# A change to a kernel

A Trainium2 kernel in Tile. Each change is traced through the code before it is run; then its result is given, and at the end why.

## The inputs

From the reference program:

~~~python
D_MODEL = 1024
BATCH = 1
SEQ = 256
DEPTH = 2
DEC_BATCH = 8
DEC_SEQ = 8
PAST_LEN = 2048
PAGE_SIZE = 128
N_META = 16
GLA_HEADS = 4
GLA_DK = D_MODEL // 2 // GLA_HEADS
GLA_DV = D_MODEL // GLA_HEADS
GLA_KEY = GLA_HEADS * GLA_DK
GLA_VAL = GLA_HEADS * GLA_DV
GATE_RANK = 16
GATE_TAU = 16.0
CHUNK = 64
CONV_CH = D_MODEL
CONV_WIDTH = 31
D_FF = 2816
EPS = 1e-6
SPLITS = (GLA_KEY, GLA_KEY, GLA_VAL, GLA_VAL, GATE_RANK, 2 * CONV_CH, D_MODEL, D_MODEL)
D_IN = GLA_KEY * 2 + GLA_VAL * 2 + GATE_RANK + 2 * CONV_CH + 2 * D_MODEL
kernel_name = "gla_conformer_conv_macaron_decode_step"
_first_inputs = setup_inputs
_narrow_inputs = setup_inputs
~~~

The reference program's inputs, by name, type and shape:

~~~text
x_prompt: float32 [1, 256, 1024]
x_sample: float32 [8, 8, 1024]
state_gla: float32 [2, 8, 4, 128, 256]
cache_conv: float32 [2, 8, 30, 1024]
meta_tokens: float32 [16, 1024]
norm_ffn1: float32 [2, 1024]
w_ffn1_gate: float32 [2, 1024, 2816]
w_ffn1_up: float32 [2, 1024, 2816]
w_ffn1_down: float32 [2, 2816, 1024]
norm_mix: float32 [2, 1024]
w_in: float32 [2, 1024, 7184]
w_decay_up: float32 [2, 16, 512]
b_decay: float32 [2, 512]
gla_norm: float32 [2, 1024]
w_dw: float32 [2, 31, 1024]
b_dw: float32 [2, 1024]
conv_norm: float32 [2, 1024]
w_pw: float32 [2, 1024, 1024]
w_out: float32 [2, 1024, 1024]
norm_ffn2: float32 [2, 1024]
w_ffn2_gate: float32 [2, 1024, 2816]
w_ffn2_up: float32 [2, 1024, 2816]
w_ffn2_down: float32 [2, 2816, 1024]
norm_final: float32 [1024]
~~~

## The kernel

This version passes the check below.

~~~python
from contextlib import ExitStack
import numpy as np
import concourse.bass as bass
import concourse.tile as tile
from concourse import mybir
from concourse._compat import with_exitstack
F32 = mybir.dt.float32
F32R = mybir.dt.float32r
U32 = mybir.dt.uint32
AF = mybir.ActivationFunctionType
ALU = mybir.AluOpType
D = 1024
KB = D // 128
DEPTH = 2
META = 16
SEQ = 256
NS = 8
LS = 8
NSAMP = NS * LS
T = SEQ + NSAMP + META
TY = SEQ + NSAMP
TP = 384
PROMPT = META + SEQ
FF = 2816
FB = FF // 128
HEADS = 4
DK = 128
DV = 256
RANK = 16
TAPS = 31
HIST = TAPS - 1
EPS = 1e-6
TAU = 16.0
UP = HIST + PROMPT
US = HIST + LS
UW = UP + NS * US
CHUNK = 128
HALF = CHUNK // 2
NCH = SEQ // CHUNK
O_Q, O_K, O_V, O_G, O_LR = 0, 512, 1024, 2048, 3072
O_A = O_LR + RANK
O_GA = O_A + D
O_MA = O_GA + D
O_MB = O_MA + D
V_F1, V_MIX, V_GLA, V_CN, V_F2, V_BDW = 0, 16, 32, 48, 64, 80
V_FIN = 96
V_DW = 104
NV = V_DW + DEPTH * KB * TAPS
C_ID = 0
C_SEQ = 128
C_PLACE = C_SEQ + NS
TAIL = NSAMP + META
N_CUM = 2 * CHUNK + 2 * TAIL
NC_CONST = C_PLACE + NSAMP
V_WIDTH = (352, 344, 344)
V_OFF = (0, 336, 680)
def weight_plan():
    plan = []
    for l in range(DEPTH):
        plan += [("gu", l, 1, i) for i in range(2 * FB)]
        plan += [("dn", l, 1, i) for i in range(4 * KB)]
        plan += [("glu", l, 0, i) for i in range(6)]
        plan += [("v", l, O_V, i) for i in range(12)]
        plan += [("glu", l, 0, i) for i in range(6, 2 * KB)]
        plan += [("in", l, O_Q, i) for i in range(4)]
        plan += [("in", l, O_K, i) for i in range(4)]
        plan += [("in", l, O_G, i) for i in range(8)]
        plan += [("in", l, O_MA, i) for i in range(8)]
        plan += [("in", l, O_MB, i) for i in range(8)]
        plan += [("pw", l, 0, i) for i in range(8)]
        plan += [("out", l, 0, i) for i in range(8)]
        plan += [("gu", l, 2, i) for i in range(2 * FB)]
        plan += [("dn", l, 2, i) for i in range(4 * KB)]
    return plan
DN_CUT = (0, 6, 11, 17, 22)
def piece_shape(kind, i):
    if kind == "dn":
        return DN_CUT[i % 4 + 1] - DN_CUT[i % 4], 128
    if kind == "v":
        return KB // 4, V_WIDTH[i // 4]
    return KB, 128
class Clocked:
    def __init__(self, eng, add):
        self.eng = eng
        self.add = add
    def __getattr__(self, name):
        fn = getattr(self.eng, name)
        def call(*args, **kw):
            out = kw["out"] if "out" in kw else args[0]
            n = 1
            for x in out.shape[1:]:
                n *= x
            self.add(n * {"reciprocal": 6.25}.get(name, 1.04) + 110.0)
            return fn(*args, **kw)
        return call
@with_exitstack
def trunk_kernel(ctx, tc, wts, x_in, vecs, consts, cumw, masks, wdecay, cache, state,
                 y_out, sp_out, ss_out, u_out):
    nc = tc.nc
    PE, ACT, POOL, SP = nc.tensor, nc.scalar, nc.gpsimd, nc.sync
    clock = {"pe": 0.0, "dve": 0.0}
    def dve_time(t):
        clock["dve"] += t
    DVE = Clocked(nc.vector, dve_time)
    def mm(out, a, b, start, stop, lanes=1):
        n = 1
        for x in b.shape[1:]:
            n *= x
        clock["pe"] += (n / 2.4 + 2.5) * (4 if b.dtype == F32 else 1) / lanes
        PE.matmul(out, a, b, start=start, stop=stop)
    cst = ctx.enter_context(tc.tile_pool(name="cst", bufs=1))
    wpool = ctx.enter_context(tc.tile_pool(name="wts", bufs=2))
    tmp = ctx.enter_context(tc.tile_pool(name="tmp", bufs=2))
    psum = ctx.enter_context(tc.tile_pool(name="psum", bufs=4, space=bass.MemoryType.PSUM))
    h = cst.tile([128, KB, T], F32, name="h")
    xh = cst.tile([128, KB, TP], F32R, name="xh")
    xl = cst.tile([128, KB, TP], F32R, name="xl")
    u = cst.tile([128, KB, UW], F32, name="u")
    vec = cst.tile([128, NV], F32, name="vec")
    con = cst.tile([128, NC_CONST], F32, name="con")
    msk = cst.tile([128, 3 * 128], U32, name="msk")
    ones_d = cst.tile([128, 128], F32, name="ones_d")
    ones_v = cst.tile([128, 128], F32, name="ones_v")
    eps = cst.tile([128, 1], F32, name="eps")
    one = cst.tile([128, 1], F32, name="one")
    scratch = cst.tile([128, 1], F32, name="scratch")
    probs = [cst.tile([128, 3, 128], F32, name=f"probs{i}") for i in range(2)]
    ident = con[:, C_ID:C_ID + 128]
    seqm = con[:, C_SEQ:C_SEQ + NS]
    place = con[:, C_PLACE:C_PLACE + NSAMP]
    def vcol(base, l, b, n=KB):
        return vec[:, base + l * n + b:base + l * n + b + 1]
    def bank(name, tag="mm", bufs=4):
        return psum.tile([128, 512], F32, tag=tag, name=name, bufs=bufs)
    def row(name, bufs=2, dt=F32):
        return tmp.tile([128, T], dt, tag=name, name=name, bufs=bufs)
    def grp(g):
        return slice(g * 128, (g + 1) * 128)
    class Weights:
        RAW = 4
        SPLIT = 5
        LEAD = 3
        def __init__(self):
            self.plan = weight_plan()
            self.raw = {}
            self.hl = {}
            self.loaded = 0
            self.split_to = 0
            self.at = -1
            self.off = [0]
            for kind, _, _, i in self.plan:
                nk, nw = piece_shape(kind, i)
                self.off.append(self.off[-1] + 128 * nk * nw)
        def load(self, upto):
            while self.loaded <= min(upto, len(self.plan) - 1):
                i = self.loaded
                nk, nw = piece_shape(self.plan[i][0], self.plan[i][3])
                t = wpool.tile([128, 1024], F32, tag="raw", name=f"raw{i}", bufs=self.RAW)
                src = wts[self.off[i]:self.off[i + 1]].rearrange("(p c) -> p c", p=128)
                for cs in self.parts(i, nk * nw):
                    SP.dma_start(t[:, cs], src[:, cs])
                self.raw[i] = t
                self.loaded += 1
        def parts(self, i, n):
            return (slice(0, n // 2), slice(n // 2, n)) if i == 0 else (slice(0, n),)
        def split(self, upto):
            while self.split_to <= min(upto, len(self.plan) - 1):
                i = self.split_to
                kind, _, off, piece = self.plan[i]
                nk, nw = piece_shape(kind, piece)
                self.load(i)
                raw = self.raw.pop(i)[:, :nk * nw]
                wh = wpool.tile([128, 1024], F32R, tag="wh", name=f"wh{i}", bufs=self.SPLIT)
                wl = wpool.tile([128, 1024], F32R, tag="wl", name=f"wl{i}", bufs=self.SPLIT)
                late = kind in ("gu", "dn", "out") or (kind == "pw" and piece < 3) or (off == O_MB and piece > 5)
                eng = DVE if late else POOL
                for cs in self.parts(i, nk * nw):
                    ACT.copy(wh[:, cs], raw[:, cs])
                    eng.tensor_tensor(out=wl[:, cs], in0=raw[:, cs], in1=wh[:, cs].bitcast(F32), op=ALU.subtract)
                self.hl[i] = [t[:, :nk * nw].rearrange("p (k c) -> p k c", k=nk) for t in (wh, wl)]
                self.split_to += 1
        def use(self, kind):
            self.at += 1
            i = self.at
            assert self.plan[i][0] == kind, (self.plan[i], kind)
            self.split(i + self.LEAD)
            self.load(self.split_to + self.RAW - 1)
            return self.hl.pop(i)
    W = Weights()
    tasks = []
    filler = [None]
    def fill():
        clock["dve"] = max(clock["dve"], clock["pe"])
        while filler[0] is not None and clock["dve"] < clock["pe"] + 1000.0:
            before = clock["dve"]
            if next(filler[0], 0) == 0:
                filler[0] = None
            if clock["dve"] == before:
                break
    due = []
    now = [0]
    def later(ticks, fn):
        due.append((now[0] + ticks, fn))
    def settle(all_of_it=False):
        for item in sorted(due, key=lambda x: x[0]):
            if all_of_it or item[0] <= now[0]:
                due.remove(item)
                item[1]()
    def tick():
        now[0] += 1
        settle()
        task = tasks.pop(0) if tasks else None
        if task is not None:
            task()
        fill()
    def mm3(out, w, a, k, start, stop, n, wk=None):
        wk = k if wk is None else wk
        wh, wl = w[0][:, wk], w[1][:, wk]
        ah, al = a[0][:, k, 0:n], a[1][:, k, 0:n]
        mm(out[:, 0:n], wh, ah, start, False)
        mm(out[:, 0:n], wh, al, False, False)
        mm(out[:, 0:n], wl, ah, False, stop)
    X = (xh, xl)
    def proj(out, w, a, n=T):
        for k in range(KB):
            mm3(out, w, a, k, k == 0, k == KB - 1, n)
            tick()
    def proj_pair(o0, o1, w0, w1, a, n=T, ready=KB - 1):
        for o, w in ((o0, w0), (o1, w1)):
            for k in range(ready):
                mm3(o, w, a, k, k == 0, False, n)
        for k in range(ready, KB):
            for o, w in ((o0, w0), (o1, w1)):
                mm3(o, w, a, k, False, k == KB - 1, n)
    class Norm:
        def __init__(self):
            self.sum = None
            self.last = None
        def add(self, src, n=T, eng=POOL):
            if self.sum is None:
                self.sum = tmp.tile([128, TP], F32, tag="ssum", name="ssum", bufs=2)
                POOL.memset(self.sum[:, n:TP], 0.0)
                ACT.activation(self.sum[:, 0:n], src, AF.Square)
            else:
                sq = row("sq", bufs=2)
                ACT.activation(sq[:, 0:n], src, AF.Square)
                eng.tensor_tensor(out=self.sum[:, 0:n], in0=self.sum[:, 0:n], in1=sq[:, 0:n], op=ALU.add)
        def rstd(self, ones, n=T):
            return self.inverse(self.mean_sqrt(ones, n), n)
        def add_last(self, src, n=T):
            self.last = row("sq", bufs=2)
            ACT.activation(self.last[:, 0:n], src, AF.Square)
        def mean_sqrt(self, ones, n=T):
            ps = bank("nrm", "aux", 2)
            mm(ps[:, 0:n], ones, self.sum[:, 0:n], True, self.last is None)
            if self.last is not None:
                mm(ps[:, 0:n], ones, self.last[:, 0:n], False, True)
            sd = row("sd", bufs=1)
            ACT.activation(sd[:, 0:n], ps[:, 0:n], AF.Sqrt, bias=eps)
            return sd
        def inverse(self, sd, n=T):
            r = row("rstd", bufs=2)
            DVE.reciprocal(r[:, 0:n], sd[:, 0:n])
            return r
    def emit_x(b, gcol, norm, n=T, add=True):
        src = h[:, b, 0:n]
        ACT.activation(xh[:, b, 0:n], src, AF.Identity, scale=gcol)
        DVE.scalar_tensor_tensor(out=xl[:, b, 0:n], in0=src, scalar=gcol, in1=xh[:, b, 0:n].bitcast(F32),
                                 op0=ALU.mult, op1=ALU.subtract)
        if add:
            norm.add(src, n)
    def ffn(norm, next_block, n=T, ready=KB - 1, aside=None):
        rstd = None
        with tc.tile_pool(name="ffn", bufs=1, reuse_waits="tile") as fp:
            ah = fp.tile([128, FB, T], F32R, name="act_hi")
            al = fp.tile([128, FB, T], F32R, name="act_lo")
            for j in range(FB):
                pg = bank("pg", *(("mm", 4), ("cv", 1))[j % 3 == 2])
                pu = bank("pu", *(("mm", 4), ("cs", 1))[j % 3 == 2])
                w0 = W.use("gu")
                if j == 8 and aside is not None:
                    aside()
                if j == 0:
                    w1 = W.use("gu")
                    proj_pair(pg, pu, w0, w1, X, n, ready)
                    rstd = norm.rstd(ones_d, n)
                else:
                    proj(pg, w0, X, n)
                DVE.tensor_tensor(out=pg[:, 0:n], in0=pg[:, 0:n], in1=rstd[:, 0:n], op=ALU.mult)
                s = row("gate", bufs=2)
                ACT.activation(s[:, 0:n], pg[:, 0:n], AF.Silu)
                if j:
                    w1 = W.use("gu")
                    proj(pu, w1, X, n)
                DVE.tensor_tensor(out=pu[:, 0:n], in0=pu[:, 0:n], in1=rstd[:, 0:n], op=ALU.mult)
                DVE.tensor_tensor(out=pu[:, 0:n], in0=pu[:, 0:n], in1=s[:, 0:n], op=ALU.mult)
                ACT.copy(ah[:, j, 0:n], pu[:, 0:n])
                DVE.tensor_tensor(out=al[:, j, 0:n], in0=pu[:, 0:n], in1=ah[:, j, 0:n].bitcast(F32),
                                  op=ALU.subtract)
            ACT.activation(scratch, eps, AF.Sqrt)
            for m in range(KB):
                pd = bank("pd")
                for q in range(4):
                    w = W.use("dn")
                    for k in range(DN_CUT[q], DN_CUT[q + 1]):
                        mm3(pd, w, (ah, al), k, k == 0, k == FB - 1, n, k - DN_CUT[q])
                DVE.scalar_tensor_tensor(out=h[:, m, 0:n], in0=pd[:, 0:n], scalar=0.5, in1=h[:, m, 0:n],
                                         op0=ALU.mult, op1=ALU.add)
                next_block(m)
    def u_sample(b):
        return u[:, b, UP:UW].rearrange("p (s w) -> p s w", s=NS)
    def mixer(l, norm, next_block):
        last = l == DEPTH - 1
        n = TY if last else T
        skip = META if last else 0
        clock["pe"] = clock["dve"] = 0.0
        mx, gl, kx = ExitStack(), ExitStack(), ExitStack()
        mp = mx.enter_context(tc.tile_pool(name="mix", bufs=1, reuse_waits="tile"))
        gp = gl.enter_context(tc.tile_pool(name="gla", bufs=1, reuse_waits="tile"))
        kp = kx.enter_context(tc.tile_pool(name="key", bufs=1, reuse_waits="tile"))
        lah = mp.tile([128, 3, 512], F32R, tag="wg", name="lah")
        lal = mp.tile([128, 3, 512], F32R, tag="sb", name="lal")
        qt = gp.tile([128, HEADS, T], F32, name="qt")
        kt = gp.tile([128, HEADS, TP], F32, name="kt")
        kuT = gp.tile([128, HEADS, 3, DK], F32, name="kuT")
        v = gp.tile([128, 3, HEADS * DV], F32, name="v")
        qz = gp.tile([128, 2 * (128 + LS)], F32, name="qz")
        kz = gp.tile([128, DK], F32, name="kz")
        POOL.memset(qz, 0.0)
        POOL.memset(kz[0:64], 0.0)
        dec = gp.tile([128, HEADS, 2 * NCH + NS], F32, name="dec")
        rT = gp.tile([128, 3], F32, name="rT")
        alr = kp.tile([128, TP], F32R, name="alr")
        wds = kp.tile([128, 512], F32R, name="wds")
        wdec = kp.tile([128, 512], F32, tag="la", name="wdec", bufs=3)
        wdr = kp.tile([128, 512], F32R, tag="la", name="wdr", bufs=3)
        lr = kp.tile([128, 3, RANK], F32, name="lr")
        la = {}
        cum = kp.tile([128, N_CUM], F32R, name="cum")
        cumr = kp.tile([128, 512], F32, tag="la", name="cumr", bufs=3)
        lrs = kp.tile([128, 3, 128], F32, name="lrs")
        ku = kp.tile([128, HEADS, TP], F32, name="ku")
        ACT.dma_start(wdec, wdecay[l])
        ACT.dma_start(cumr[:, 0:N_CUM], cumw)
        for t in (kt, ku):
            POOL.memset(t[:, :, T:TP], 0.0)
        POOL.memset(lrs, 0.0)
        for c in (RANK, 64 + RANK):
            POOL.memset(lrs[:, :, c:c + 1], 1.0)
        ACT.copy(cum, cumr[:, 0:N_CUM])
        ACT.copy(wds[0:64], wdec[0:64])
        ACT.copy(wdr[64:128], wdec[64:128])
        POOL.tensor_tensor(out=wds[64:128], in0=wdec[64:128], in1=wdr[64:128].bitcast(F32), op=ALU.subtract)
        cnorm = Norm()
        ready = [0]
        def conv_gen():
            for b in range(KB):
                while b >= ready[0]:
                    yield 1
                acc = bank("acc", "cv", 1)
                acs = bank("acs", "cs", 1)
                us = u_sample(b)
                accs = acs[:, 0:NSAMP].rearrange("p (s w) -> p s w", s=NS)
                for i in range(TAPS):
                    wcol = vec[:, V_DW + (l * KB + b) * TAPS + i:V_DW + (l * KB + b) * TAPS + i + 1]
                    for o, src in ((acc[:, skip:PROMPT], u[:, b, skip + i:PROMPT + i]), (accs, us[:, :, i:i + LS])):
                        if i == 0:
                            DVE.tensor_scalar(out=o, in0=src, scalar1=wcol, scalar2=vcol(V_BDW, l, b),
                                              op0=ALU.mult, op1=ALU.add)
                        else:
                            DVE.scalar_tensor_tensor(out=o, in0=src, scalar=wcol, in1=o, op0=ALU.mult, op1=ALU.add)
                    if i == TAPS - 1:
                        ACT.copy(u[:, b, 0:SEQ], acc[:, META:PROMPT])
                        ACT.copy(u[:, b, SEQ:TY], acs[:, 0:NSAMP])
                        if not last:
                            ACT.copy(u[:, b, TY:T], acc[:, 0:META])
                        cnorm.add(u[:, b, 0:n], n)
                    yield 1
        conv = conv_gen()
        def decay_lr():
            for c in (0, 64):
                ACT.copy(lrs[:, :, c:c + RANK].bitcast(F32R), lr)
            POOL.tensor_tensor(out=lrs[:, :, 32:32 + RANK], in0=lr, in1=lrs[:, :, 0:RANK], op=ALU.subtract)
        def decay_alr():
            pt = bank("plr", "aux", 2)
            for g in range(3):
                PE.transpose(pt[:, grp(g)], lrs[:, g], ident)
                clock["pe"] += 108.0
            ACT.copy(alr, pt[:, :TP])
        pz = {}
        def decay_z(g):
            pz[g] = bank("pz", *(("aux", 2) if g < 2 else ("mm", 4)))
            mm(pz[g], alr[:, grp(g)], wds, True, True)
            la[g] = kp.tile([128, 512], F32, tag="la", name="la", bufs=3)
            ACT.activation(la[g], pz[g], AF.Abs)
        def decay_exp():
            for g in range(3):
                ACT.activation(la[g], la[g], AF.Exp, scale=-1.0)
        def decay_ln():
            for g in range(3):
                ACT.activation(la[g], la[g], AF.Ln, bias=one)
        def decay_min(g):
            DVE.scalar_tensor_tensor(out=la[g], in0=pz[g], scalar=0.0, in1=la[g], op0=ALU.min, op1=ALU.subtract)
        def decay_split(g):
            ACT.copy(lah[:, g], la[g])
            POOL.tensor_tensor(out=lal[:, g], in0=la[g], in1=lah[:, g].bitcast(F32), op=ALU.subtract)
        def cumulate(out, hd, g):
            hs = slice(hd * DK, (hd + 1) * DK)
            m = cum[:, 0:2 * CHUNK] if g < NCH else cum[:, 2 * CHUNK:N_CUM]
            mm(out, lah[:, g, hs], m, True, False)
            mm(out, lal[:, g, hs], m, False, True)
        def decay_prompt(hd):
            pb = bank("pb", "aux", 2)
            for g in range(NCH):
                cumulate(pb[:, 2 * g * CHUNK:2 * (g + 1) * CHUNK], hd, g)
            v4 = pb.rearrange("p (g x c) -> p g x c", g=NCH, x=2)
            for dst, x, sign in ((qt, 0, 1.0), (kt, 0, -1.0), (ku, 1, 1.0)):
                ACT.activation(dst[:, hd, 0:SEQ].rearrange("p (g c) -> p g c", g=NCH), v4[:, :, x], AF.Exp,
                               scale=sign / TAU)
            ACT.activation(dec[:, hd, 0:2 * NCH], pb[:, CHUNK - 1::CHUNK], AF.Exp, scale=1.0 / TAU)
        def decay_tail(h0):
            pb = bank("pbt", "aux", 2)
            for e in range(2):
                cumulate(pb[:, 2 * e * TAIL:2 * (e + 1) * TAIL], h0 + e, NCH)
            v4 = pb[:, 0:4 * TAIL].rearrange("p (h x c) -> p h x c", h=2, x=2)
            hh = slice(h0, h0 + 2)
            for dst, x, sign in ((qt, 0, 1.0), (kt, 0, -1.0), (ku, 1, 1.0)):
                ACT.activation(dst[:, hh, SEQ:T], v4[:, :, x], AF.Exp, scale=sign / TAU)
            ACT.activation(dec[:, hh, 2 * NCH:], v4[:, :, 0, LS - 1:NSAMP:LS], AF.Exp, scale=1.0 / TAU)
        def decay_end():
            POOL.memset(ku[:, :, CHUNK - 1:SEQ:CHUNK], 1.0)
        def v_proj(i):
            nw = V_WIDTH[i]
            nv = nw - (RANK if i == 0 else 0)
            pv = [bank("pv", *(("aux", 2) if i == 0 and g < 2 else ("mm", 4))) for g in range(3)]
            def evict(g):
                if i == 0:
                    ACT.activation(lr[:, g], pv[g][:, nv:nw], AF.Identity, scale=rT[:, g:g + 1])
                ACT.activation(v[:, g, V_OFF[i]:V_OFF[i] + nv], pv[g][:, :nv], AF.Identity, scale=rT[:, g:g + 1])
            for c in range(4):
                wh, wl = W.use("v")
                for g in range(3):
                    for k in range(2):
                        kk = 2 * c + k
                        mm(pv[g][:, :nw], xh[:, kk, grp(g)], wh[:, k], kk == 0, False)
                        mm(pv[g][:, :nw], xl[:, kk, grp(g)], wh[:, k], False, False)
                        mm(pv[g][:, :nw], xh[:, kk, grp(g)], wl[:, k], False, kk == KB - 1)
                        tick()
                    if c == 3:
                        evict(g)
        shared = {}
        def glu_block(j):
            pa, pg = bank("pa"), bank("pga")
            w0 = W.use("glu")
            if j == 0:
                w1 = W.use("glu")
                proj_pair(pg, pa, w0, w1, X)
                shared["rstd"] = norm.rstd(ones_d)
                pt = bank("rT", "aux", 2)
                for g in range(3):
                    mm(pt[:, g:g + 1], norm.sum[:, grp(g)], ones_d[:, 0:1], True, True)
                sT = tmp.tile([128, 3], F32, tag="sT", name="sT", bufs=1)
                ACT.activation(sT, pt[:, 0:3], AF.Sqrt, bias=eps)
                DVE.reciprocal(rT, sT)
            else:
                proj(pg, w0, X)
            DVE.tensor_tensor(out=pg[:, :T], in0=pg[:, :T], in1=shared["rstd"], op=ALU.mult)
            s = row("gate", bufs=2)
            ACT.activation(s, pg[:, :T], AF.Sigmoid)
            if j:
                w1 = W.use("glu")
                proj(pa, w1, X)
            DVE.tensor_tensor(out=pa[:, :T], in0=pa[:, :T], in1=shared["rstd"], op=ALU.mult)
            DVE.tensor_tensor(out=u[:, j, HIST:HIST + META], in0=pa[:, TY:T], in1=s[:, TY:T], op=ALU.mult)
            DVE.tensor_tensor(out=u[:, j, HIST + META:UP], in0=pa[:, :SEQ], in1=s[:, :SEQ], op=ALU.mult)
            DVE.tensor_tensor(
                out=u_sample(j)[:, :, HIST:US],
                in0=pa[:, SEQ:TY].rearrange("p (s w) -> p s w", s=NS),
                in1=s[:, SEQ:TY].rearrange("p (s w) -> p s w", s=NS), op=ALU.mult)
            SP.dma_start(u_out[l, j], u[:, j])
            ready[0] = j + 1
            if j == 0:
                filler[0] = conv
        for j in range(3):
            glu_block(j)
        rstd = shared["rstd"]
        v_proj(0)
        at = {0: decay_lr, 20: decay_alr, 50: decay_exp, 54: decay_ln, 118: decay_end}
        for g in range(3):
            at.update({44 + g: lambda g=g: decay_z(g), 63 + 2 * g: lambda g=g: decay_min(g),
                       66 + 4 * g: lambda g=g: decay_split(g)})
        for hd in range(HEADS):
            at[82 + 5 * hd] = lambda hd=hd: decay_prompt(hd)
        at.update({103: lambda: decay_tail(0), 109: lambda: decay_tail(2)})
        tasks.extend([at.get(k) for k in range(119)])
        v_proj(1)
        v_proj(2)
        for j in range(3, KB):
            glu_block(j)
        assert not tasks
        for hd in range(HEADS):
            pq = bank("pq")
            proj(pq, W.use("in"), X, n)
            DVE.scalar_tensor_tensor(out=pq[:, 0:n], in0=pq[:, 0:n], scalar=DK ** -0.5, in1=rstd[:, 0:n],
                                     op0=ALU.mult, op1=ALU.mult)
            DVE.tensor_tensor(out=qt[:, hd, 0:n], in0=pq[:, 0:n], in1=qt[:, hd, 0:n], op=ALU.mult)
        def transposes(hd):
            pt = bank("ptr", "aux", 2)
            for g in range(3):
                PE.transpose(pt[:, grp(g)], ku[:, hd, grp(g)], ident)
                clock["pe"] += 108.0
            ACT.copy(kuT[:, hd], pt[:, :384].rearrange("p (g d) -> p g d", g=3))
            if hd == 0:
                ACT.copy(kz[64:128], pt[64:128, grp(2)])
        for hd in range(HEADS):
            pk = bank("pk")
            proj(pk, W.use("in"), X)
            DVE.tensor_tensor(out=pk[:, :T], in0=pk[:, :T], in1=rstd, op=ALU.mult)
            DVE.tensor_tensor(out=kt[:, hd, :T], in0=pk[:, :T], in1=kt[:, hd, :T], op=ALU.mult)
            DVE.tensor_tensor(out=ku[:, hd, :T], in0=pk[:, :T], in1=ku[:, hd, :T], op=ALU.mult)
            tasks.extend([None] * (7 if hd else 17) + [lambda hd=hd: transposes(hd)])
        def gate_block(b, fn, dst):
            pg = bank("pgate")
            proj(pg, W.use("in"), X, n)
            DVE.tensor_tensor(out=pg[:, 0:n], in0=pg[:, 0:n], in1=rstd[:, 0:n], op=ALU.mult)
            if dst is not None:
                ACT.activation(dst[:, b, 0:n], pg[:, 0:n], fn)
            else:
                s = row("gate", bufs=2)
                ACT.activation(s[:, 0:n], pg[:, 0:n], fn)
                POOL.tensor_tensor(out=wg[:, b, 0:n], in0=wg[:, b, 0:n], in1=s[:, 0:n], op=ALU.mult)
        wg = mp.tile([128, KB, T], F32, tag="wg", name="wg")
        sb = mp.tile([128, KB, T], F32, tag="sb", name="sb")
        gate_block(0, AF.Silu, wg)
        gate_block(1, AF.Silu, wg)
        gate_block(2, AF.Silu, wg)
        while tasks:
            tick()
        kx.close()
        hp = gl.enter_context(tc.tile_pool(name="heads", bufs=1, reuse_waits="tile"))
        s0 = {}
        def load_s0(i):
            if i < 2 * HEADS:
                t = hp.tile([128, NS // 2, DV], F32, tag="s0", name="s0", bufs=3)
                SP.dma_start(t, state[l, i // 2, i % 2])
                s0[i] = t
        for i in range(3):
            load_s0(i)
        def meta_keys(hd, eng=POOL):
            eng.tensor_copy(out=kz[64:128], in_=kuT[64:128, hd, 2])
        def scores(hd, st):
            ps = bank("sc")
            for g in range(3):
                e = min((g + 1) * 128, n)
                mm(ps[:, g * 128:e], kt[:, hd, grp(g)], qt[:, hd, g * 128:e], True, True)
            DVE.copy_predicated(probs[hd % 2].rearrange("p g c -> p (g c)")[:, :n], msk[:, :n], ps[:, :n])
        def prompt_state(hd, st, part):
            vs = slice(hd * DV, (hd + 1) * DV)
            pu = bank("upd", "aux", 2)
            if part == 0:
                sp = st["sp"] = hp.tile([128, 3, DV], F32, tag="sp", name="sp", bufs=1)
                mm(pu[:, 0:DV], kz, v[:, 2, vs], True, True)
                ACT.activation(sp[:, 0], pu[:, 0:DV], AF.Identity, scale=dec[:, hd, 1:2])
                return
            sp = st["sp"]
            for g in range(NCH):
                mm(pu[:, g * DV:(g + 1) * DV], kuT[:, hd, g], v[:, g, vs], True, True)
            for g in range(NCH):
                if g:
                    ACT.activation(sp[:, 2 * g], sp[:, 1], AF.Identity, scale=dec[:, hd, 2 * g + 1:2 * g + 2])
                DVE.scalar_tensor_tensor(out=sp[:, 1], in0=sp[:, 2 * g], scalar=dec[:, hd, 2 * g:2 * g + 1],
                                         in1=pu[:, g * DV:(g + 1) * DV], op0=ALU.mult, op1=ALU.add)
            SP.dma_start(sp_out[l, hd], sp[:, 1])
        def prompt_out(hd, st, vb):
            sp = st["sp"]
            pr = probs[hd % 2]
            o = st["o", vb] = bank("o")
            vs = slice(hd * DV + vb * 128, hd * DV + (vb + 1) * 128)
            ss = slice(vb * 128, (vb + 1) * 128)
            for g in range(NCH):
                mm(o[:, grp(g)], v[:, g, vs], pr[:, g], True, False)
                mm(o[:, grp(g)], sp[:, 2 * g, ss], qt[:, hd, grp(g)], False, True)
            mm(o[:, SEQ:n], v[:, 2, vs], pr[:, 2, 0:n - SEQ], True, False)
        def mask_ku(hd, st):
            km = st["km"] = hp.tile([64, NS, DK], F32, tag="km", name="km", bufs=1)
            src = kuT[0:64, hd, 2]
            POOL.tensor_tensor(out=km, in0=src.unsqueeze(1).to_broadcast([64, NS, DK]),
                               in1=seqm[0:64].unsqueeze(2).to_broadcast([64, NS, DK]), op=ALU.mult)
        def spread_q(hd):
            q5 = qz.rearrange("p (e x) -> p e x", e=2)[:, :, 0:128].rearrange("p e (j c) -> p e j c", c=32)
            POOL.tensor_copy(out=q5[:, :, :, 0:LS],
                             in_=qt[:, hd, SEQ:TY].rearrange("p (e j t) -> p e j t", e=2, t=LS))
        def sample_out(hd, st):
            po = bank("pso", "aux", 2)
            for e in range(2):
                for j in range(NS // 2):
                    c = 128 * e + 32 * j
                    mm(po[32 * j:32 * j + 32, 0:DV], qz[:, c:c + 32], s0[2 * hd + j // 2][:, 2 * (j % 2) + e],
                       e == 0, e == 1, 4)
            os = st["os"] = hp.tile([128, DV], F32, tag="os", name="os", bufs=1)
            ACT.copy(os, po[:, 0:DV])
        def sample_place(hd, st):
            for vb in range(2):
                mm(st["o", vb][:, SEQ:TY], st["os"][:, vb * 128:(vb + 1) * 128], place, False, True)
        def sample_state(hd, st, p):
            km = st["km"]
            pus = [bank("upds", "aux", 2) for _ in range(2)]
            for jj in range(2):
                for e in range(2):
                    r = slice(32 * e, 32 * e + 32)
                    mm(pus[e][:, jj * DV:(jj + 1) * DV], km[r, 4 * e + 2 * p + jj], v[r, 2, hd * DV:(hd + 1) * DV],
                       True, True, 2)
            t = s0.pop(2 * hd + p)
            for jj in range(2):
                for e in range(2):
                    i = 2 * jj + e
                    c = 2 * NCH + 4 * e + 2 * p + jj
                    DVE.scalar_tensor_tensor(out=t[:, i], in0=t[:, i], scalar=dec[:, hd, c:c + 1],
                                             in1=pus[e][:, jj * DV:(jj + 1) * DV], op0=ALU.mult, op1=ALU.add)
            later(4, lambda: SP.dma_start(ss_out[l, hd, p], t))
            later(12, lambda: load_s0(2 * hd + p + 3))
        def head_evict(hd, st):
            ot = st["ot"] = hp.tile([128, 2, T], F32, tag="ot", name="ot", bufs=1)
            st["n"] = Norm()
            for vb in range(2):
                ACT.copy(ot[:, vb, 0:n], st["o", vb][:, 0:n])
                st["n"].add(ot[:, vb, 0:n], n)
        def head_norm_a(hd, st):
            st["sd"] = st["n"].mean_sqrt(ones_v, n)
        def head_norm_b(hd, st):
            r = st["n"].inverse(st["sd"], n)
            ot = st["ot"]
            for vb in range(2):
                b = 2 * hd + vb
                DVE.scalar_tensor_tensor(out=ot[:, vb, 0:n], in0=ot[:, vb, 0:n], scalar=vcol(V_GLA, l, b),
                                         in1=r[:, 0:n], op0=ALU.mult, op1=ALU.mult)
                POOL.tensor_tensor(out=wg[:, b, 0:n], in0=wg[:, b, 0:n], in1=ot[:, vb, 0:n], op=ALU.mult)
        cn = {}
        def conv_norm_a():
            cn["sd"] = cnorm.mean_sqrt(ones_d, n)
        def conv_norm_b():
            cn["r"] = cnorm.inverse(cn["sd"], n)
        def conv_scale(b):
            cb = u[:, b, 0:n]
            DVE.scalar_tensor_tensor(out=cb, in0=cb, scalar=vcol(V_CN, l, b), in1=cn["r"][:, 0:n],
                                     op0=ALU.mult, op1=ALU.mult)
        def conv_act(b):
            ACT.activation(u[:, b:b + KB // 2, 0:n], u[:, b:b + KB // 2, 0:n], AF.Silu)
        def conv_flush():
            while next(conv, 0):
                pass
            filler[0] = None
        def conv_split(b):
            cb = u[:, b, 0:n]
            ACT.copy(cn["ch"][:, b, 0:n], cb)
            DVE.tensor_tensor(out=cn["cl"][:, b, 0:n], in0=cb, in1=cn["ch"][:, b, 0:n].bitcast(F32), op=ALU.subtract)
        hs = [{} for _ in range(HEADS)]
        def head_start(hd):
            st = hs[hd]
            return {0: lambda: (scores(hd, st), spread_q(hd), mask_ku(hd, st)), 1: lambda: prompt_state(hd, st, 0),
                    2: lambda: prompt_state(hd, st, 1)}
        def head_tasks(hd):
            st = hs[hd]
            at = {
                0: lambda: prompt_out(hd, st, 0),
                3: lambda: prompt_out(hd, st, 1),
                5: lambda: sample_out(hd, st),
                9: lambda: sample_state(hd, st, 0),
                12: lambda: (sample_place(hd, st), head_evict(hd, st)),
                15: lambda: sample_state(hd, st, 1),
            }
            if hd + 1 < HEADS:
                at.update({24: lambda: head_norm_a(hd, st), 28: lambda: head_norm_b(hd, st)})
                at[8] = lambda: meta_keys(hd + 1)
                at.update({21 + k: f for k, f in head_start(hd + 1).items()})
            else:
                at.update({7: conv_flush, 13: conv_norm_a, 17: conv_norm_b, 18: lambda: head_norm_a(hd, st),
                           27: lambda: head_norm_b(hd, st), 28: lambda: conv_act(0), 30: lambda: conv_act(KB // 2)})
                for b, k in enumerate((19, 20, 21, 22, 23, 24, 25, 26)):
                    at[k] = lambda b=b: conv_scale(b)
            return [at.get(k) for k in range(29 if hd + 1 < HEADS else 31)]
        at = head_start(0)
        tasks.extend([at.get(k) for k in range(9)])
        for hd in range(HEADS):
            tasks.extend(head_tasks(hd))
        for b in range(3, KB):
            gate_block(b, AF.Silu, wg)
        for b in range(KB):
            gate_block(b, AF.Sigmoid, None)
        for b in range(KB):
            if b == 3:
                while tasks:
                    tick()
                settle(True)
                gl.close()
                lp = mx.enter_context(tc.tile_pool(name="late", bufs=1, reuse_waits="tile"))
                cn["ch"] = lp.tile([128, KB, T], F32R, name="ch")
                cn["cl"] = lp.tile([128, KB, T], F32R, name="cl")
                mh = lp.tile([128, KB, T], F32R, name="mh")
                ml = lp.tile([128, KB, T], F32R, name="ml")
                for c in range(KB):
                    tasks.extend([None, None, lambda c=c: conv_split(c)])
            gate_block(b, AF.Sigmoid, sb)
        while tasks:
            tick()
        C = (cn["ch"], cn["cl"])
        def merge(b, pp):
            DVE.tensor_tensor(out=pp[:, 0:n], in0=pp[:, 0:n], in1=sb[:, b, 0:n], op=ALU.mult)
            DVE.tensor_tensor(out=pp[:, 0:n], in0=pp[:, 0:n], in1=wg[:, b, 0:n], op=ALU.add)
            ACT.copy(mh[:, b, 0:n], pp[:, 0:n])
            DVE.tensor_tensor(out=ml[:, b, 0:n], in0=pp[:, 0:n], in1=mh[:, b, 0:n].bitcast(F32),
                              op=ALU.subtract)
        p0, p1 = bank("pw"), bank("pw")
        w0, w1 = W.use("pw"), W.use("pw")
        proj_pair(p0, p1, w0, w1, C, n)
        merge(0, p0)
        merge(1, p1)
        for b in range(2, KB):
            pp = bank("pw")
            proj(pp, W.use("pw"), C, n)
            merge(b, pp)
        def residual(b, po):
            DVE.tensor_tensor(out=h[:, b, 0:n], in0=po[:, 0:n], in1=h[:, b, 0:n], op=ALU.add)
            next_block(b)
        M = (mh, ml)
        p0, p1 = bank("po"), bank("po")
        w0, w1 = W.use("out"), W.use("out")
        proj_pair(p0, p1, w0, w1, M, n)
        residual(0, p0)
        residual(1, p1)
        for b in range(2, KB):
            po = bank("po")
            proj(po, W.use("out"), M, n)
            residual(b, po)
        mx.close()
    with tc.manual_schedule():
        SP.dma_start(vec[:, :V_DW], vecs[:, :V_DW])
        SP.dma_start(h[:, 0:2], x_in[:, 0:2])
        W.load(1)
        SP.dma_start(h[:, 2:5], x_in[:, 2:5])
        SP.dma_start(h[:, 5:KB], x_in[:, 5:KB])
        W.load(W.RAW - 1)
        DVE.memset(eps, EPS)
        DVE.memset(ones_d, 1.0 / D)
        DVE.memset(ones_v, 1.0 / DV)
        ACT.activation(scratch, eps, AF.Square)
        DVE.memset(one, 1.0)
        for p in probs:
            DVE.memset(p, 0.0)
        def block_to(base, l, n=T):
            nm = Norm()
            return nm, (lambda b: emit_x(b, vcol(base, l, b), nm, n))
        def side_loads(l):
            ACT.dma_start(u, cache[l])
            if l == 0:
                SP.dma_start(con, consts)
                SP.dma_start(msk, masks)
                SP.dma_start(vec[:, V_DW:], vecs[:, V_DW:])
                zero = tmp.tile([128, KB], F32, tag="zero", name="zero", bufs=1)
                DVE.memset(zero, 0.0)
                for t in (xh, xl):
                    ACT.copy(t[:, :, T:TP], zero.unsqueeze(2).to_broadcast([128, KB, TP - T]))
        norm = Norm()
        for b in range(KB):
            emit_x(b, vcol(V_F1, 0, b), norm, add=False)
            if b == 1:
                W.split(1)
        W.split(2)
        for b in range(KB):
            norm.add(h[:, b], eng=DVE)
        for l in range(DEPTH):
            n = TY if l == DEPTH - 1 else T
            nxt, to = block_to(V_MIX, l)
            ffn(norm, to, ready=KB - 1 if l else 2, aside=lambda: side_loads(l))
            norm = nxt
            nxt, to = block_to(V_F2, l, n)
            mixer(l, norm, to)
            norm = nxt
            if l + 1 < DEPTH:
                nxt, to = block_to(V_F1, l + 1)
            else:
                nxt = Norm()
                to = lambda b, nm=nxt: (nm.add if b < KB - 1 else nm.add_last)(h[:, b, 0:TY], TY)
            ffn(norm, to, n)
            norm = nxt
        r = norm.rstd(ones_d, TY)
        for b in range(KB):
            DVE.scalar_tensor_tensor(out=h[:, b, 0:TY], in0=h[:, b, 0:TY], scalar=vec[:, V_FIN + b:V_FIN + b + 1],
                                     in1=r[:, 0:TY], op0=ALU.mult, op1=ALU.mult)
            SP.dma_start(y_out[:, b], h[:, b, 0:TY])
def kernel(**inputs):
    import concourse.bacc as bacc
    from concourse.bass_utils import run_bass_kernel_spmd
    a = {k: np.asarray(v) for k, v in inputs.items()}
    f32 = np.float32
    def blocks(w):
        k, n = w.shape
        return w.reshape(k // 128, 128, n).transpose(1, 0, 2)
    win = [blocks(a["w_in"][l]) for l in range(DEPTH)]
    sq = {("pw", l): blocks(a["w_pw"][l]) for l in range(DEPTH)}
    sq.update({("out", l): blocks(a["w_out"][l]) for l in range(DEPTH)})
    ffw = {(l, f, x): blocks(a[f"w_ffn{f}_{x}"][l])
           for l in range(DEPTH) for f in (1, 2) for x in ("gate", "up", "down")}
    flat = []
    for kind, l, off, i in weight_plan():
        nk, nw = piece_shape(kind, i)
        if kind == "gu":
            src = ffw[l, off, ("gate", "up")[i % 2]][:, :, i // 2 * 128:(i // 2 + 1) * 128]
        elif kind == "dn":
            m, c = divmod(i, 4)
            src = ffw[l, off, "down"][:, DN_CUT[c]:DN_CUT[c + 1], m * 128:(m + 1) * 128]
        elif kind == "glu":
            o = (O_GA, O_A)[i % 2] + i // 2 * 128
            src = win[l][:, :, o:o + 128]
        elif kind == "v":
            m, c = divmod(i, 4)
            ks = slice(c * nk, (c + 1) * nk)
            src = win[l][:, ks, off + V_OFF[m]:off + (V_OFF + (HEADS * DV,))[m + 1]]
            if m == 0:
                src = np.concatenate([src, win[l][:, ks, O_LR:O_LR + RANK]], axis=2)
        elif kind == "in":
            src = win[l][:, :, off + i * nw:off + (i + 1) * nw]
        else:
            src = sq[kind, l][:, :, i * nw:(i + 1) * nw]
        assert src.shape == (128, nk, nw)
        flat.append(src.reshape(-1))
    wts = np.concatenate(flat)
    tok = np.concatenate([a["x_prompt"][0], a["x_sample"].reshape(NSAMP, D), a["meta_tokens"]], axis=0)
    x_in = np.ascontiguousarray(tok.T.reshape(KB, 128, T).transpose(1, 0, 2))
    def cols(v):
        return v.reshape(-1, 128).T
    vecs = np.empty((128, NV), f32)
    for base, name in ((V_F1, "norm_ffn1"), (V_MIX, "norm_mix"), (V_GLA, "gla_norm"), (V_CN, "conv_norm"),
                       (V_F2, "norm_ffn2"), (V_BDW, "b_dw")):
        vecs[:, base:base + 16] = cols(a[name])
    vecs[:, V_FIN:V_FIN + 8] = cols(a["norm_final"])
    vecs[:, V_DW:] = a["w_dw"].reshape(DEPTH, TAPS, KB, 128).transpose(3, 0, 2, 1).reshape(128, -1)
    consts = np.zeros((128, NC_CONST), f32)
    consts[:, C_ID:C_ID + 128] = np.eye(128, dtype=f32)
    pos = np.arange(CHUNK)
    src_pos, dst_pos = pos[:, None], pos[None, :]
    cumw = np.zeros((128, N_CUM), f32)
    cumw[:, 0:CHUNK] = (np.where((src_pos >= HALF) & (src_pos <= dst_pos), 1, 0)
                        - np.where((src_pos < HALF) & (src_pos > dst_pos), 1, 0))
    cumw[:, CHUNK:2 * CHUNK] = src_pos > dst_pos
    cumw[:, 2 * CHUNK - 1] = pos < HALF
    for lo, c in [(i * LS, LS) for i in range(NS)] + [(NSAMP, META)]:
        r = slice(lo, lo + c)
        cumw[r, 2 * CHUNK + lo:2 * CHUNK + lo + c] = src_pos[:c] <= dst_pos[:, :c]
        cumw[r, 2 * CHUNK + TAIL + lo:2 * CHUNK + TAIL + lo + c] = src_pos[:c] > dst_pos[:, :c]
    for s in range(NS):
        consts[s * LS:(s + 1) * LS, C_SEQ + s] = 1
        e, j = divmod(s, NS // 2)
        for t in range(LS):
            consts[32 * j + LS * e + t, C_PLACE + s * LS + t] = 1
    tri = np.triu(np.ones((CHUNK, CHUNK), np.uint32))
    masks = np.zeros((128, 3, 128), np.uint32)
    for g in range(NCH):
        masks[:, g] = tri
    masks[64:64 + META, 2, 64:64 + META] = tri[:META, :META]
    for s in range(NS):
        r = slice(s * LS, (s + 1) * LS)
        masks[r, 2, r] = tri[:LS, :LS]
    wdec = np.zeros((DEPTH, 128, HEADS * DK), f32)
    for c in (0, 32, 64):
        wdec[:, c:c + RANK] = a["w_decay_up"]
    for c in (0, 64):
        wdec[:, c + RANK] = a["b_decay"]
    cache = np.zeros((DEPTH, 128, KB, UW), f32)
    cc = a["cache_conv"].reshape(DEPTH, NS, HIST, KB, 128).transpose(0, 4, 3, 1, 2)
    cache[:, :, :, UP:].reshape(DEPTH, 128, KB, NS, US)[...] = 0
    cview = cache[:, :, :, UP:].reshape(DEPTH, 128, KB, NS, US).copy()
    cview[..., :HIST] = cc
    cache[:, :, :, UP:] = cview.reshape(DEPTH, 128, KB, NS * US)
    state = np.ascontiguousarray(
        a["state_gla"].reshape(DEPTH, 2, 2, 2, HEADS, DK, DV).transpose(0, 4, 2, 5, 3, 1, 6)
        .reshape(DEPTH, HEADS, 2, DK, NS // 2, DV))
    feeds = {
        "wts": wts, "x_in": x_in, "vecs": vecs,
        "consts": consts, "cumw": cumw, "masks": masks.reshape(128, 384), "wdecay": wdec, "cache": cache, "state": state,
    }
    outs = {
        "y": (128, KB, TY), "sp": (DEPTH, HEADS, DK, DV),
        "ss": (DEPTH, HEADS, 2, DK, NS // 2, DV), "u": (DEPTH, KB, 128, UW),
    }
    nc = bacc.Bacc("TRN2", target_bir_lowering=False, num_devices=1)
    args = [nc.dram_tensor(f"in_{k}", v.shape, mybir.dt.from_np(v.dtype), kind="ExternalInput").ap()
            for k, v in feeds.items()]
    args += [nc.dram_tensor(f"out_{k}", s, F32, kind="ExternalOutput").ap() for k, s in outs.items()]
    with tile.TileContext(nc) as tc:
        trunk_kernel(tc, *args)
    res = run_bass_kernel_spmd(nc, [{f"in_{k}": v for k, v in feeds.items()}], core_ids=[0]).results[0]
    y = np.asarray(res["out_y"]).transpose(2, 1, 0).reshape(TY, D)
    ub = np.asarray(res["out_u"])
    up = ub[:, :, :, UP - HIST:UP].transpose(0, 3, 1, 2).reshape(DEPTH, 1, HIST, D)
    us = ub[:, :, :, UP:].reshape(DEPTH, KB, 128, NS, US)[..., US - HIST:]
    us = us.transpose(0, 3, 4, 1, 2).reshape(DEPTH, NS, HIST, D)
    sp = np.asarray(res["out_sp"]).reshape(DEPTH, 1, HEADS, DK, DV)
    ss = np.asarray(res["out_ss"]).reshape(DEPTH, HEADS, 2, DK, 2, 2, DV).transpose(0, 5, 2, 4, 1, 3, 6)
    ss = ss.reshape(DEPTH, NS, HEADS, DK, DV)
    c = np.ascontiguousarray
    return (c(y[:SEQ].reshape(1, SEQ, D)), c(y[SEQ:].reshape(NS, LS, D)), c(sp), c(up), c(ss), c(us))
~~~

## The check

Each version is built for the chip and then run in the instruction-level simulator with its race detector on. The run must end, and the outputs must be finite and agree with the reference within bounds. A version can fail by a data race, a semaphore race, a deadlock, NaN or inf, wrong values, a read of memory that it has not written, or a refusal by the build. The simulator fills memory that was never written with NaN and refuses most reads of bytes that still belong to an earlier tile. Tile gives a tile its slot at its first write; tiles of one tag take their slots in the order in which the code first writes them, while other ready work may be reordered; a deadlock over slots is found when the kernel is built. The race detector takes semaphore waits and drains, with what follows from them, as order. Queue order serves between TensorE's matmuls and transposes, except in the row-tile case below; on another engine it does not order a compute instruction's write after an earlier compute instruction's read, whatever the distance. It also counts as data races, when nothing orders them, two engines on one PSUM bank and 32-partition quadrant, reads included; two matmuls from different row tiles of one tiling mode into one bank and quadrant; and two Pool instructions in which different Q7 cores both read or both write the same 16 partitions, the cores being counted from each operand's start partition. A wait on an engine's compute instruction covers its earlier compute instructions. Most reads of SBUF or PSUM bytes last written under another tensor's name are refused, padding included.

## Change 1, to the kernel above

~~~diff
--- before.py
+++ after.py
@@ -403,7 +403,7 @@
             DVE.scalar_tensor_tensor(out=la[g], in0=pz[g], scalar=0.0, in1=la[g], op0=ALU.min, op1=ALU.subtract)
         def decay_split(g):
             ACT.copy(lah[:, g], la[g])
-            POOL.tensor_tensor(out=lal[:, g], in0=la[g], in1=lah[:, g].bitcast(F32), op=ALU.subtract)
+            DVE.tensor_tensor(out=lal[:, g], in0=la[g], in1=lah[:, g].bitcast(F32), op=ALU.subtract)
         def cumulate(out, hd, g):
             hs = slice(hd * DK, (hd + 1) * DK)
             m = cum[:, 0:2 * CHUNK] if g < NCH else cum[:, 2 * CHUNK:N_CUM]
@@ -674,11 +674,11 @@
                 at[8] = lambda: meta_keys(hd + 1)
                 at.update({21 + k: f for k, f in head_start(hd + 1).items()})
             else:
-                at.update({7: conv_flush, 13: conv_norm_a, 17: conv_norm_b, 18: lambda: head_norm_a(hd, st),
-                           27: lambda: head_norm_b(hd, st), 28: lambda: conv_act(0), 30: lambda: conv_act(KB // 2)})
-                for b, k in enumerate((19, 20, 21, 22, 23, 24, 25, 26)):
-                    at[k] = lambda b=b: conv_scale(b)
-            return [at.get(k) for k in range(29 if hd + 1 < HEADS else 31)]
+                at.update({17: conv_flush, 19: lambda: head_norm_a(hd, st), 22: conv_norm_a, 26: conv_norm_b,
+                           35: lambda: head_norm_b(hd, st), 36: lambda: conv_act(0), 37: lambda: conv_act(KB // 2)})
+                for b in range(KB):
+                    at[27 + b] = lambda b=b: conv_scale(b)
+            return [at.get(k) for k in range(29 if hd + 1 < HEADS else 38)]
         at = head_start(0)
         tasks.extend([at.get(k) for k in range(9)])
         for hd in range(HEADS):
@@ -688,7 +688,7 @@
         for b in range(KB):
             gate_block(b, AF.Sigmoid, None)
         for b in range(KB):
-            if b == 3:
+            if b == 4:
                 while tasks:
                     tick()
                 settle(True)
~~~

### Trace

1. The diff, in order.
 (a) `decay_split`: the subtraction into `lal[:, g]` moves from POOL to DVE. It touches `lal` (tag "sb"), `la[g]`, `lah` (tag "wg") and the host-side `clock["dve"]`.
 (b) The last head's task table: `conv_flush` 7→17, `head_norm_a` 18→19, `conv_norm_a` 13→22, `conv_norm_b` 17→26, `conv_scale` 19..26→27..34, `head_norm_b` 27→35, `conv_act` 28 and 30→36 and 37. Tags "sd", "rstd", "ssum", "sq" and PSUM tags "aux", "cv", "cs" are touched.
 (c) The list length for that head goes 31→38.
 (d) The drain and the `gl.close()` point move from `b == 3` to `b == 4`.

2. Hunk (a). Operands are `la[g]` [128, 512] F32, `lah[:, g].bitcast(F32)` and output `lal[:, g]` F32R, all in SBUF from partition 0. The same form, SBUF F32 minus bitcast F32R into an F32R tile on DVE, is used in `emit_x`. The Trainium skill's page on the Vector engine warns of two SBUF inputs starting in different quadrants; here both start in quadrant 0, so the hang condition is not met. The ACT write of `lah` and the DVE read are a cross-engine dependency that Tile tracks. `lal` is read by `cumulate` on TensorE from task 82 on, while the splits sit at 66, 70 and 74. Legal and ordered.

3. Side effect of (a): `Clocked` adds 512·1.04+110 ≈ 642 ns per split, so `fill()` advances the convolution a little less at those points. `conv_gen` is a host generator whose `ready` check is unaffected, and `conv_flush` exhausts whatever remains. Only pacing changes.

4. Hunk (c), counts. After `head_start(0)` there are 9 entries, then 3·29 = 87, then 38: 134 tasks. Ticks before the new drain: five Silu blocks give 40, eight Sigmoid blocks into `wg` give 64, and `sb` blocks 0..3 give 32, totalling 136. So 134 tasks fit, and `while tasks: tick()` would finish any rest. Before the change: 127 against 128. Consistent.

5. Hunk (d). After the drain, `ch`, `cl`, `mh`, `ml` are opened in pool "late", and 24 entries hold the eight `conv_split` calls. Blocks 4..7 give 32 ticks, and a second `while tasks` follows before `C` is used. `sb` blocks 0..3 are now written before `gl.close()`; `sb` lives in `mp`, which stays open, and its tag was last used by `lal`, read last in `decay_tail`. No space grows, because the same pools are open together as before.

6. Hunk (b), does the data order hold? `conv_flush` at 17 precedes `conv_norm_a` at 22, so `cnorm.sum` holds all eight blocks. `conv_scale` at 27..34 follows `conv_norm_b` at 26, and `conv_act` at 36 and 37 follows all scales. `b=b` binds each block. Keys 27..34 do not collide with 35. `head_evict` at 12 precedes `head_norm_a` at 19. Values come out in the right order.

7. Slots for "ssum" and "sq". `cnorm.sum` holds one "ssum" slot from conv block 0 until the matmul in `conv_norm_a`. The head sums use the other: head 3's is written at task 12, after head 2's was read at its task 24, and is read at 19. "sq" tiles are released by the addition that follows each. Two slots suffice.

8. Slots for "rstd", `bufs=2`. The mixer's `shared["rstd"]` holds one until the last `gate_block`. The other is taken by heads 0, 1 and 2 in turn, then by `conv_norm_b` at 26, released after `conv_scale` at 34, then by `head_norm_b` at 35. This order of first writes, conv then head 3, is the one that matters below.

9. Slots for "sd": `sd = row("sd", bufs=1)` in `mean_sqrt`, so one slot. For heads 0..2 the write at 24 and the read at 28 enclose no other `mean_sqrt`. In the old table, conv wrote "sd" at 13, and `inverse(cn["sd"], n)` read it at 17; head 3 wrote at 18 and read at 27. Lifetimes were disjoint. In the new table head 3 writes at 19 and is read at 35, while conv writes at 22 and is read at 26. Two tiles of a one-slot tag are alive together.

10. Is there a path that frees the slot in time? Conv's Sqrt `ACTIVATE` at 22 needs head 3's "sd" released, and its only reader is `DVE.reciprocal(r[:, 0:n], sd[:, 0:n])` in `head_norm_b`, traced at 35. Under `tc.manual_schedule()` the code's order puts that reciprocal on DVE behind the conv reciprocal at 26 and the scales at 27..34. The conv reciprocal needs conv's "sd", which needs the slot. That is a cycle: conv Sqrt → head reciprocal → conv reciprocal → conv Sqrt.

11. Could reordering break it by running head 3's reciprocal early? It first-writes an "rstd" tile, and conv's "rstd" tile is first written earlier in code order. Tiles of one tag take slots in that order, so head 3's reciprocal must follow conv's whatever else moves. It also needs the slot that `conv_scale` frees, since the mixer's `rstd` occupies the other. The cycle stands either way.

12. PSUM, briefly: "nrm" banks use tag "aux" with two slots; head 3's is freed by its own Sqrt at 19, before conv's at 22. The "cv" and "cs" banks see only a later flush. No fault there.

13. Weighing: the engine move, tick counts and pool point are sound. The one fault is the crossing of two "sd" tiles on a single slot, present in both layers and on every schedule, and a slot cycle surfaces while the kernel is built, before any value is computed. The forecast is a deadlock.

Verdict before the run: it deadlocks (chance of passing: 3 in 100).

### Result

The version deadlocked.

~~~text
DeadlockException: Deadlock detected!
Tile sd_5306 (needed by I-5307, InstActivation from kernel.py::259) is waiting for a slot of tag 'sd' (without tag= or offset=, a tile's tag is its name) of pool 'tmp' (bufs=1); all of that tag's slots are held by sd_5293.
Tile raw137_5318 (needed by I-5319, InstDMACopy from kernel.py::161) is waiting for a slot of tag 'raw' of pool 'wts' (bufs=4); all of that tag's slots are held by raw133_5051, raw134_5131, raw135_5199, raw136_5276.
If the tiles on a line above must be live at the same time, raise bufs= for their tag or give some of them another tag.
  line 890, in kernel: with tile.TileContext(nc) as tc:
~~~

## Trying a fix

Step 9 found it: `sd_5306`, needed by I-5307, is conv's Sqrt output at 22, while `sd_5293` is head 3's, written at 19 and held until 35. `raw137_5318` likely waits only behind that blocked ACTIVATE. Conv's pair must finish before `head_norm_a`.

~~~diff
--- before.py
+++ after.py
@@ -675,5 +675,5 @@
                 at.update({21 + k: f for k, f in head_start(hd + 1).items()})
             else:
-                at.update({17: conv_flush, 19: lambda: head_norm_a(hd, st), 22: conv_norm_a, 26: conv_norm_b,
+                at.update({17: conv_flush, 19: conv_norm_a, 22: conv_norm_b, 26: lambda: head_norm_a(hd, st),
                            35: lambda: head_norm_b(hd, st), 36: lambda: conv_act(0), 37: lambda: conv_act(KB // 2)})
                 for b in range(KB):
~~~

Conv writes "sd" at 19 and reads it at 22; head 3 writes it at 26 and reads it at 35, so one slot serves. The flush at 17 still precedes conv's sum being read, "rstd" is still first written by conv and then head 3, and the key set and the 38 entries stay the same. Head 3's "ssum" lives longer, but conv's is the only other one. The remaining risk is a fault in the moved split or pool point that the deadlock hid. Chance of passing: 93 in 100.

The patched version passed the check.

The run confirms that the build ends and the outputs pass with disjoint "sd" lifetimes, 19 to 22 and 26 to 35; the patched version was not run on a chip. The patch cures the fault and gives up only the placing of head 3's Sqrt ahead of the convolution's. The engine move and the drain at `b == 4` stay, though no run tested either alone. `bufs=2` for "sd" is another place, untried, at the cost of space.

## Why change 1 failed

The rule is that a later tile of a one-slot tag waits for the last reader of the earlier one, so that reader must not depend on the waiting tile. It comes from the stated check, by which slots go out at first writes in code order, and from `sd = row("sd", bufs=1)` in `mean_sqrt`. The first kernel was protected by lifetimes that did not cross, 13 to 17 and 18 to 27.

On a chip. The build stops while the instructions are being ordered, so no program exists and nothing reaches a chip.

The trace in hindsight. Step 9 decided it: it set the two "sd" lifetimes against `bufs=1`, and the message names that tag and slot count. Step 11 closed the escape by reordering through the "rstd" tiles.

Step 10 leaned on the effect of `tc.manual_schedule()`, whose behaviour is not printed; step 11 made that unnecessary. Step 2 likened the new subtraction to the one in `emit_x`, which is a `scalar_tensor_tensor` that first multiplies by `gcol`; the plain `tensor_tensor` form on DVE stands in `conv_split`, and the step's conclusion is unchanged. The patched version keeps the DVE subtraction in `decay_split`, the 38 entries and the drain at `b == 4`, and it passed, which agrees with steps 2 to 5 for the changes taken together. The trace named no second fault, and the run showed none.

To carry over. When tasks are moved in a schedule table, write down for each one-slot tag the first-write and last-read positions of every tile, and see which intervals cross. For each crossing, check whether the reader that would free the slot must itself wait for the blocked writer, through data, queue order or another tag's slots; if it must, the build deadlocks.
